# A change to a kernel

A Trainium2 kernel in Tile for eight cores. Each change is traced through the code before it is run; then its result is given, and at the end why.

## The inputs

From the reference program:

~~~python
D_MODEL = 2048
BATCH = 1
SEQ = 256
DEPTH = 2
N_META = 16
D_MIX = 2 * D_MODEL
EPS = 1e-6
POOL_WIDTH = D_MIX // 4
POOL_WINDOWS = (2, 4, 8, 16)
POOL_GROUP = POOL_WIDTH // 4
SSD_WIDTH = D_MIX // 2
SSD_HEADDIM = 64
SSD_HEADS = SSD_WIDTH // SSD_HEADDIM
SSD_GROUPS = 4
SSD_STATE = 128
SSD_CONV = 4
SSD_CHUNK = 128
SSD_CONV_DIM = SSD_WIDTH + 2 * SSD_GROUPS * SSD_STATE
ATTN_WIDTH = D_MIX // 4
ATTN_HEADDIM = 128
ATTN_HEADS = ATTN_WIDTH // ATTN_HEADDIM
ATTN_KV_HEADS = 2
IDX_HEADS = 16
IDX_HEADDIM = 64
INDEX_TOPK = 256
Q_BLOCK = 128
ROPE_THETA = 500000.0
ROPE_FRACTION = 4
SPLIT_SIZES = (POOL_WIDTH, POOL_WIDTH,
               SSD_WIDTH, SSD_CONV_DIM, SSD_HEADS,
               ATTN_HEADS * ATTN_HEADDIM,
               ATTN_KV_HEADS * ATTN_HEADDIM,
               ATTN_KV_HEADS * ATTN_HEADDIM,
               ATTN_WIDTH,
               IDX_HEADS * IDX_HEADDIM, IDX_HEADDIM, IDX_HEADS)
D_IN = sum(SPLIT_SIZES)
def setup_float32(seed: int = 0) -> dict:
    key = jax.random.key(0)
    ks = jax.random.split(key, 14)
    f = jnp.float32
    x = jax.random.normal(ks[0], (BATCH, SEQ, D_MODEL), f)
    meta_tokens = jax.random.normal(ks[1], (N_META, D_MODEL), f)
    pre_norm_w = 1.0 + 0.1 * jax.random.normal(ks[2], (DEPTH, D_MODEL), f)
    post_norm_w = 1.0 + 0.1 * jax.random.normal(ks[3], (DEPTH, D_MODEL), f)
    w_in = jax.random.normal(ks[4], (DEPTH, D_MODEL, D_IN), f) * D_MODEL ** -0.5
    pool_w = jax.random.normal(ks[5], (DEPTH, len(POOL_WINDOWS), POOL_GROUP, POOL_GROUP), f) * POOL_GROUP ** -0.5
    pool_scale = 1.0 + 0.1 * jax.random.normal(ks[6], (DEPTH, POOL_WIDTH), f)
    conv_w = jax.random.normal(ks[7], (DEPTH, SSD_CONV, SSD_CONV_DIM), f) * SSD_CONV ** -0.5
    conv_b = 0.01 * jax.random.normal(ks[8], (DEPTH, SSD_CONV_DIM), f)
    dt0 = jnp.exp(jax.random.uniform(ks[9], (DEPTH, SSD_HEADS), f)
                  * (math.log(0.1) - math.log(0.001)) + math.log(0.001))
    dt_bias = dt0 + jnp.log(-jnp.expm1(-dt0))
    a_log = jnp.log(jax.random.uniform(ks[10], (DEPTH, SSD_HEADS), f, minval=1.0, maxval=16.0))
    d_skip = 1.0 + 0.1 * jax.random.normal(ks[11], (DEPTH, SSD_HEADS), f)
    ssd_norm_w = 1.0 + 0.1 * jax.random.normal(ks[12], (DEPTH, SSD_WIDTH), f)
    w_out = jax.random.normal(ks[13], (DEPTH, D_MIX, D_MODEL), f) * D_MIX ** -0.5
    return {'x': x, 'meta_tokens': meta_tokens, 'pre_norm_w': pre_norm_w, 'post_norm_w': post_norm_w,
            'w_in': w_in, 'pool_w': pool_w, 'pool_scale': pool_scale, 'conv_w': conv_w, 'conv_b': conv_b,
            'dt_bias': dt_bias, 'a_log': a_log, 'd_skip': d_skip, 'ssd_norm_w': ssd_norm_w, 'w_out': w_out}
def setup_float32(seed=0):
    import zlib
    import numpy as np
    out = dict(_drawn_inputs(seed))
    spreads = {}
    factors = {'conv_b': 4.119}
    for name, (base, spread) in spreads.items():
        noise = np.random.default_rng([zlib.crc32(name.encode()), seed]).standard_normal(out[name].shape)
        drawn = base * np.exp(spread * noise) if base else spread * noise
        out[name] = __import__('jax').numpy.asarray(drawn.astype(out[name].dtype))
    for name, factor in factors.items():
        out[name] = (out[name] * factor).astype(out[name].dtype)
    return out
def setup_inputs():
    return {k: jnp.asarray(v).astype(jnp.bfloat16) for k, v in setup_float32(0).items()}
~~~

## The kernel

This version passes the check below. Parts that the changes do not touch are left out, as marked.

~~~python
import math
import numpy as np
import ml_dtypes
from concourse import mybir, bass
BF = mybir.dt.bfloat16
F32 = mybir.dt.float32
AF = mybir.ActivationFunctionType
OP = mybir.AluOpType
AX = mybir.AxisListType
G8 = [list(range(8))]
T = 272
TT = [(0, 128), (128, 128), (256, 16)]
D = 2048
NK = 16
NEG = -1.0e30
GONE = -3.0e38
# ... lines 17 to 27 left out
def _consts():
    t = np.arange(T)
    ident = np.eye(128, dtype=np.float32)
    ones = np.ones((128, 128), np.float32)
    pq = np.zeros((128, 128), np.float32)
# ... lines 33 to 40 left out
    dk = np.zeros((128, 128), np.float32)
    pk = np.zeros((128, 128), np.float32)
    for i in range(64):
        dk[i, i] = dk[i, 64 + i] = 1.0
    pk[:64, :64] = pi[:64, :64]
    pk[:64, 64:] = pi[:64, :64]
    delta = np.zeros((128, 34), np.float32)
# ... lines 48 to 57 left out
    def rope(rot, d, reps):
        half = rot // 2
        inv = np.power(np.float32(500000.0), -(np.arange(half, dtype=np.float32) * 2.0 / rot)).astype(np.float32)
        ang = t.astype(np.float32)[None, :] * inv[:, None]
        c = np.ones((d, T), np.float32)
        s = np.zeros((d, T), np.float32)
        c[:half] = np.cos(ang)
        c[half:rot] = np.cos(ang)
        s[:half] = np.sin(ang)
        s[half:rot] = np.sin(ang)
        return np.tile(c, (reps, 1)), np.tile(s, (reps, 1))
# ... lines 69 to 74 left out
    pcb = np.zeros((8, 128, 3 * T + 34), np.float32)
    pcf = np.zeros((8, 128, T + 128), np.float32)
# ... lines 77 to 90 left out
def kernel(tc, ins, outs):
# ... lines 92 to 106 left out
    with es:
        cpool = es.enter_context(tc.sbuf_pool(name="cpool", bufs=1))
        wpool = es.enter_context(tc.sbuf_pool(name="wpool", bufs=1))
        wk = es.enter_context(tc.sbuf_pool(name="wk", bufs=1))
# ... lines 111 to 114 left out
        def ps_mm(shape, dt=F32, name="pmm"):
            return psA.tile(shape, dt, name=name, tag="mm")
        def ps_ix(shape, dt=F32, name="pix"):
            return psI.tile(shape, dt, name=name, tag="ix")
        def ps_cv(shape, dt=F32, name="pcv"):
            return psC.tile(shape, dt, name=name, tag="cv")
        def ps_at(shape, dt=F32, name="pat"):
# ... lines 122 to 132 left out
        xpool = p0.enter_context(tc.sbuf_pool(name="xpool", bufs=1))
        paced = []
        def wdma(out_, in_, depth=3):
            i = nc.sync.dma_start(out=out_, in_=in_)
            if len(paced) >= depth:
                tc.add_manual_dep(i.ins, paced[-depth].ins.name,
                                  mybir.DependencyInfo(mybir.DependencyClass.Sync, mybir.DependencyReason.DATA), reason="pace")
# ... lines 140 to 145 stand in the diff
            nc.sync.dma_start(out=xt[0][16:128, cs], in_=ins["x"][0, 0:112, cs])
            if h == 0:
                nc.scalar.dma_start(out=idt[:], in_=id_d[:, :])
                nc.scalar.dma_start(out=pw0[:], in_=ins["pre_norm_w"][0].rearrange("(m p) -> m p", p=128))
            nc.scalar.dma_start(out=xt[0][0:16, cs], in_=ins["meta_tokens"][:, cs])
            nc.scalar.dma_start(out=xt[1][:, cs], in_=ins["x"][0, 112:240, cs])
            nc.sync.dma_start(out=xt[2][0:16, cs], in_=ins["x"][0, 240:256, cs])
        lnexp_set()
# ... lines 154 to 161 stand in the diff
        ident, ones, identf = idt[:], C("ones"), idtf[:]
        epst = cpool.tile([128, 1], F32, name="epst")
        nc.vector.memset(epst[:], EPS)
# ... lines 165 to 170 left out
        def load_w(l, name, segs, width, pieces=2):
            t = wpool.tile([128, NK, width], BF, name=f"w{l}_{name}", tag=f"w_{name}")
# ... lines 173 to 190 left out
        def load_params(l):
            q = nc.gpsimd
            pr = cpool.tile([50, 128], BF, name=f"p{l}_rows")
# ... lines 194 to 209 left out
        def prep_params(l):
            d = P[l]
            pt = ps_cv([128, 50], BF, name="ppar")
            nc.tensor.transpose(pt[:], d["rows"][:], ident[:50, :50])
            c = cpool.tile([128, 56], F32, name=f"p{l}_cols")
            nc.vector.tensor_copy(c[:, 0:50], pt[:])
            for i in range(2):
                for hh in range(2):
                    nc.vector.tensor_copy(c[hh * 64:hh * 64 + 64, 50 + i:51 + i], d["ab"][hh * 64:hh * 64 + 64, 8 + 2 * i + hh:9 + 2 * i + hh])
            d["prew"], d["postw"] = c[:, 0:16], c[:, 16:32]
            d["cw"] = [[c[:, 32 + 4 * i + k:33 + 4 * i + k] for k in range(4)] + [c[:, 44 + i:45 + i]] for i in range(3)]
            nc.vector.tensor_scalar(out=c[:, 52:55], in0=c[:, 44:47], scalar1=40.0, scalar2=None, op0=OP.add)
            d["cb40"] = [c[:, 52 + i:53 + i] for i in range(3)]
            d["sc"] = [c[:, 47 + i:48 + i] for i in range(5)]
            dg = cpool.tile([128, 3, 4, 128], BF, name=f"diag{l}", tag="diag")
            for i in (0, 1, 2):
                eng = nc.vector if l == 0 and i < 2 else nc.gpsimd
                for k in range(4):
                    eng.tensor_scalar(out=dg[:, i, k, :], in0=ident, scalar1=d["cw"][i][k], scalar2=None, op0=OP.mult)
            d["diag"] = dg
        def load_rest(l, after=None):
# ... lines 231 to 245 left out
        pcb = cpool.tile([128, 3 * T + 34], BF, name="pcb")
        pcf = cpool.tile([128, T + 128], F32, name="pcf")
# ... lines 248 to 253 left out
        def load_cols(l, nm):
            c0, n = {"iq": (sp * 128 + 9760, 128), "bc": (par * 512 + grp * 128 + 6144, 128), "pv": (sp * 128, 128),
# ... lines 256 to 271 left out
        Cq, Sq, Ci, Si = (cf[:, i * T:(i + 1) * T] for i in range(4))
        es.enter_context(tc.manual_schedule(engines={mybir.EngineType.PE, mybir.EngineType.DVE}))
        prewf = cpool.tile([128, NK], F32, name="prewf")
        pw_w = ps_mm([128, T], name="pwarm")
# ... lines 276 to 283 left out
        junk = xpool.tile([128, D], BF, name="junk")
        for i, (t0, n) in enumerate(TT):
            aord(nc.scalar.activation(junk[:n, :], xt[i][:n, :], AF.Square, accum_out=ss0[:n, i:i + 1]))
        for i, (t0, n) in enumerate(TT):
            aord(nc.scalar.activation(rs0[:n, i:i + 1], ss0[:n, i:i + 1], AF.Ln, bias=epst[:n], scale=1.0 / D))
            aord(nc.scalar.activation(rs0[:n, i:i + 1], rs0[:n, i:i + 1], AF.Exp, scale=-0.5))
        rsr = xpool.tile([128, 8, 34], F32, name="rsr0", tag="rsr")
        prr = ps_cv([128, T], name="prr")
        def first_rs():
            for i, (t0, n) in enumerate(TT):
                dr = xpool.tile([128, 128], F32, name=f"dr{i}")
                nc.vector.tensor_scalar(out=dr[:n, :n], in0=identf[:n, :n], scalar1=rs0[:n, i:i + 1], scalar2=None, op0=OP.mult)
                nc.tensor.matmul(prr[:, t0:t0 + n], lhsT=onesf[:n, :], rhs=dr[:n, :n], start=True, stop=True)
            nc.vector.tensor_copy(rsr[:].rearrange("p r f -> p (r f)"), prr[:])
# ... lines 298 to 304 stand in the diff
            for nm in ("z", "aq", "pg", "ag"):
                load_cols(0, nm)
            load_params(1)
            nc.sync.dma_start(out=xo[0][0:34, :], in_=ins["x"][0, bass.ds(34 * (sp * 7 // 8) + 18 * ((sp + 7) // 8), 34), :])
            nc.sync.dma_start(out=xo[0][34:50, :], in_=ins["meta_tokens"][:, :])
            load_rest(0)
        def load_next():
            load_small(1)
            for nm in ("iq", "bc", "pv", "x", "aq", "z", "pg", "ag"):
# ... lines 314 to 322 left out
        class Bg:
# ... lines 324 to 326 left out
            def gen(self):
                for nm, w, c0, evac in self.items:
                    ps = ps_mm([128, T], name="pproj")
# ... lines 330 to 343 left out
            def to(self, n):
                while self.n < n and self.step():
                    pass
# ... lines 347 to 350 left out
            def flush(self):
                if self.side is not None:
# ... lines 353 to 356 left out
        def sigmoid(src, bias40, nm):
            sg = wk.tile([128, T], F32, name=nm, tag="sg", bufs=2)
# ... lines 359 to 361 left out
            nc.scalar.activation(sg[:], sg[:], AF.Exp, scale=-1.0)
            return sg
        def warm(n):
# ... lines 365 to 370 stand in the diff
                urhs = lambda k: uT[:, k, :]
            else:
                urhs = lambda k: u_all[k // 8][:, :, (k % 8) * 34:(k % 8 + 1) * 34]
            rrow = rsr[:].rearrange("p r f -> p (r f)")
            p = P[l]
            Wl = W[l]
            TAGS = {"bcy_all": "big1", "osb_t": "big1", "orvp": "kv_all", "orv1": "yg", "orv2": "bcg", "ot0": "E0", "ot1": "E1", "ot2": "E2", "ot3": "E3", "hb": "ub", "sq": "sqt", "sq2": "sqt", "ysq": "sqt", "selb": "rp1", "rsg": "srs", "tp": "tp", "hp": "kv_all2", "ssr": "work0", "ss_all": "work1"}
# ... lines 378 to 413 stand in the diff
                hold["iq"] = ps
            def ev_x(i):
                def f(ps):
                    nc.vector.memset(xps[i][:, 0:3], 0.0)
# ... lines 418 to 424 stand in the diff
            def ev_gate(nm):
                def f(ps):
                    zr = wt([128, T], BF, nm + "r")
                    nc.vector.tensor_tensor(out=zr[:], in0=ps[:], in1=rrow, op=OP.mult)
                    hold[nm] = zr
                    hold[nm + "s"] = sigmoid(zr[:], c40[:], "sg" + nm)
                return f
            def ev_silu(outap, nm):
                def f(ps):
                    zr = wt([128, T], BF, nm)
                    nc.vector.tensor_tensor(out=zr[:], in0=ps[:], in1=rrow, op=OP.mult)
                    sg = sigmoid(zr[:], c40[:], "sg" + nm)
                    nc.gpsimd.tensor_tensor(out=outap, in0=zr[:], in1=sg[:], op=OP.mult)
                return f
            tiles = {"small": ("small", 0, ev_small), "iq": ("iq", 0, ev_iq), "bc": ("bc", 0, ev_x(2)), "pv": ("pv", 0, ev_pv),
# ... lines 440 to 445 stand in the diff
            end = {nm: 16 * (i + 1) for i, nm in enumerate(order)}
            S, I, B, V, X0, X1, AQ = (end[nm] for nm in ("small", "iq", "bc", "pv", "x0", "x1", "aq"))
            events = []
            def on(pos):
                def deco(f):
                    events.append((pos, len(events), f))
                    return f
                return deco
            chunks = [(0, 3), (3, 3), (6, 2)]
            Es, dws, rws, Ms, Pts = [], {}, [], [], []
            n_ = {}
# ... lines 457 to 474 stand in the diff
            @on(S + 10)
# ... lines 476 to 482 stand in the diff
                aord(nc.scalar.activation(dab[:], dtr[:], AF.Abs))
                aord(nc.scalar.activation(dab[:], dab[:], AF.Exp, scale=-1.0))
# ... lines 485 to 488 left out
            @on(S + 18)
            def _():
                dt = n_["dt"] = wt([128, 3, 4], F32, "dt")
                nc.vector.scalar_tensor_tensor(out=dt[:], in0=n_["dtr"][:], scalar=0.0, in1=n_["dab"][:], op0=OP.max, op1=OP.add)
                da = wt([128, 3, 4], F32, "da")
# ... lines 494 to 514 stand in the diff
                    o = (0, 272, 416)[i]
                    nc.scalar.activation(nd[:n, o:o + T - t0], pd[:n, t0:], AF.Relu, scale=-1.0, bias=ccol[:n, i, h:h + 1])
                nc.scalar.activation(E[:, 0:416], nd[:, 0:416], AF.Exp, scale=-1.0)
# ... lines 518 to 524 stand in the diff
                with tc.collective(replica_groups=G8, shared_outs=[qi_r[:]], sems=1, stream="b") as cc:
                    (rc,) = cc.sems
                    inc = cc.remote_dma_broadcast_einops(qi_r[:], qi[:], remote_sem=rc, rearrange="R p S f -> S p R f")
                    cc.wait_inc(rc, inc, acquire=[qi_r[:]])
                with tc.collective(replica_groups=G8, shared_outs=[kv_all[:]], sems=1, stream="a") as cc:
                    (rc,) = cc.sems
                    inc = cc.remote_dma_broadcast_einops(kv_all[:], smb[0:64, :], remote_sem=rc, repeat="R p f -> S p R f")
# ... lines 532 to 553 stand in the diff
                def _():
                    pc = ps_cv([128, T], name="pconv")
# ... lines 556 to 558 left out
                @on(c1)
                def _():
                    pc, sg = n_["pc", i]
                    nc.vector.scalar_tensor_tensor(out=outap, in0=pc[:], scalar=p["cw"][i][4], in1=sg[:], op0=OP.add, op1=OP.mult)
            conv(2, B + 6, B + 18, bcy[:, 0, :])
            conv(0, X0 + (10 if l else 24), X0 + (24 if l else 38), xs[:, 0, :])
            conv(1, X1 + (10 if l else 16), X1 + (24 if l else 30), xs[:, 1, :])
# ... lines 566 to 572 stand in the diff
                else:
                    nc.vector.tensor_scalar(out=rw[:m, :], in0=pr[:m, :], scalar1=0.0, scalar2=None, op0=OP.max)
                rws.append((rw, m, dws[h2, c]))
# ... lines 576 to 618 stand in the diff
                    (rc,) = cc.sems
                    inc = cc.remote_dma_broadcast_einops(bcy_all[:], bcy[:].rearrange("p a t -> p (a t)"), remote_sem=rc, repeat="R p f -> S p R f")
                    cc.wait_inc(rc, inc, acquire=[bcy_all[:]])
# ... lines 622 to 641 stand in the diff
                rope(n_["kT"][:], n_["kraw"][:], n_["kraw"][:], C("pq"), Cq, Sq, ps_at)
            if l == 0:
                on(I)(load_next)
                on(X1 + 90)(lambda: prep_params(1))
                on(X1 + 100)(own_residual)
            G = V + (36 if l else 30)
            @on(G)
            def _():
                bcg = n_["bcg"] = wt([128, 2, 2 * T], BF, "bcg")
                nc.vector.tensor_copy(bcg[:], n_["bcy_all"][:, bass.ds((vp // 2) * 2, 2), :])
            @on(G + 3)
            def _():
                bcg = n_["bcg"]
                Bt, Ct = bcg[:, 0, 0:T], bcg[:, 1, 0:T]
# ... lines 656 to 668 stand in the diff
                    Ms.append(M)
# ... lines 670 to 696 stand in the diff
                nc.scalar.activation(ysq[:, i, :], yg[:, i, :], AF.Square)
            for i in range(2):
                on(Q + 3 * i)(lambda i=i: ssd_out(i))
# ... lines 700 to 722 stand in the diff
                with tc.collective(replica_groups=G8, shared_outs=[mt_all[:]], sems=1, stream="a") as cc:
# ... lines 724 to 750 stand in the diff
            def _():
                for Pt, st, qn, kend in Pts:
                    nc.vector.reciprocal(st[:qn, 3:4], st[:qn, 2:3])
                    nc.vector.tensor_scalar(out=Pt[:qn, :kend], in0=Pt[:qn, :kend], scalar1=st[:qn, 3:4], scalar2=None, op0=OP.mult)
            @on(AQ + 25)
            def _():
# ... lines 757 to 767 stand in the diff
                pz = n_["pz"] = ps_cv([128, T], name="pz")
                for i in range(2):
                    nc.tensor.matmul(pz[:], lhsT=Wl["pw"][:, i, :], rhs=n_["bcg"][:, i, T:2 * T], start=i == 0, stop=i == 1)
# ... lines 771 to 777 stand in the diff
                zp = wt([128, T], BF, "pgs")
                nc.vector.scalar_tensor_tensor(out=zp[:], in0=n_["pz"][:], scalar=p["sc"][0], in1=hold["pg"][:], op0=OP.mult, op1=OP.mult)
                nc.vector.tensor_tensor(out=mix[:, 0, :], in0=zp[:], in1=hold["pgs"][:], op=OP.mult)
                for i in range(2):
                    nc.vector.scalar_tensor_tensor(out=mix[:, 1 + i, :], in0=yg[:, i, :], scalar=p["sc"][1 + i], in1=rsg[:], op0=OP.mult, op1=OP.mult)
            for pos, _i, f in sorted(events, key=lambda e: e[:2]):
                bg.to(pos)
                f()
# ... lines 786 to 792 stand in the diff
            for m in range(5):
                pre[m] = obank(m)
# ... lines 795 to 797 left out
            nc.vector.tensor_tensor(out=zo[:], in0=po_at[:], in1=hold["ag"][:], op=OP.mult)
            nc.vector.tensor_tensor(out=mix[:, 3, :], in0=zo[:], in1=hold["ags"][:], op=OP.mult)
# ... lines 800 to 803 left out
            t1 = wt([128, 16, 34], F32, "nt1")
# ... lines 805 to 817 left out
            for pc in range(4):
                for m4 in range(4):
                    m = pc * 4 + m4
                    if m in pre:
                        po_, k0 = pre[m], 3
                    else:
                        po_, k0 = obank(m), 0
# ... lines 825 to 832 left out
                with tc.collective(replica_groups=G8, shared_outs=[orv[pc]], sems=1, stream="ab"[pc % 2]) as cc:
                    (rc,) = cc.sems
                    inc = cc.remote_dma_broadcast_einops(orv[pc], osb_t[:, pc], remote_sem=rc, rearrange="R p S f -> S p R f")
                    cc.wait_inc(rc, inc, acquire=[orv[pc]])
# ... lines 837 to 858 left out
            if l == 0:
# ... lines 860 to 865 left out
                for h in range(2):
                    nc.vector.tensor_tensor(out=ub[:, h], in0=tp[:, H[h], :], in1=hp[:, H[h], :], op=OP.add)
                    with tc.collective(replica_groups=G8, shared_outs=[u_all[h][:]], sems=1, stream="ab"[h]) as cc:
                        (rc,) = cc.sems
                        inc = cc.remote_dma_broadcast_einops(u_all[h][:], ub[:, h].rearrange("p m f -> p (m f)"), remote_sem=rc, repeat="R p f -> S p R f")
                        cc.wait_inc(rc, inc, acquire=[u_all[h][:]])
# ... lines 872 to 883 left out
                with tc.collective(replica_groups=G8, shared_outs=[rsr[:]], sems=1, stream="a") as cc:
                    (rc,) = cc.sems
                    inc = cc.remote_dma_broadcast_einops(rsr[:], r2[:], remote_sem=rc, repeat="R p f -> S p R f")
                    cc.wait_inc(rc, inc, acquire=[rsr[:]])
            else:
# ... lines 889 to 899 left out
                for a in range(4):
# ... lines 901 to 908 left out
                    with tc.collective(replica_groups=G8, shared_outs=[oq[a]], sems=1, stream="ab"[a % 2]) as cc:
                        (rc,) = cc.sems
                        inc = cc.remote_dma_broadcast_einops(oq[a], ot[:], remote_sem=rc, repeat="R p f -> S p R f")
                        cc.wait_inc(rc, inc, acquire=[oq[a]])
# ... lines 913 to 915 left out
~~~

## The check

Each version is built for the chip and then run in the instruction-level simulator with its race detector on. The run must end, and the outputs must be finite and agree with the reference within bounds. A version can fail by a data race, a semaphore race, a deadlock, NaN or inf, wrong values, a read of memory that it has not written, or a refusal by the build. The simulator fills memory that was never written with NaN and refuses most reads of bytes that still belong to an earlier tile. Tile gives a tile its slot at its first write; tiles of one tag take their slots in the order in which the code first writes them, while other ready work may be reordered; a deadlock over slots is found when the kernel is built.

## Change 1, to the kernel above

~~~diff
--- before.py
+++ after.py
@@ -140,6 +140,9 @@
             paced.append(i)
         xt = [xpool.tile([128, D], BF, name=f"xt{i}", tag=f"xt{i}") for i in range(3)]
         idt = cpool.tile([128, 128], BF, name="idt")
+        wz = xpool.tile([128, T], BF, name="wz")
+        nc.vector.memset(wz[:], 0.0)
+        nc.vector.memset(xt[2][:], 0.0)
         pw0 = cpool.tile([16, 128], BF, name="pw0")
         for h in range(2):
             cs = slice(h * 1024, (h + 1) * 1024)
@@ -154,8 +157,6 @@
         idtf = cpool.tile([128, 128], F32, name="idtf")
         nc.scalar.dma_start(out=idtf[:], in_=idf_d[:, :])
         cb = cpool.tile([128, cb_np.shape[1]], BF, name="cb")
-        wz = xpool.tile([128, T], BF, name="wz")
-        nc.vector.memset(wz[:], 0.0)
         def C(n, w=None):
             o, k = off[n]
             return cb[:, o:o + (w or k)]
@@ -298,7 +299,7 @@
         def first_u(m):
             pt = ps_ix([128, T], BF, name="ptx")
             for i, (t0, n) in enumerate(TT):
-                nc.tensor.transpose(pt[:, t0:t0 + n], xt[i][:n, m * 128:(m + 1) * 128], ident[:n, :n])
+                nc.tensor.matmul(pt[:, t0:t0 + n], lhsT=xt[i][:, m * 128:(m + 1) * 128], rhs=ident[:, :n], is_transpose=True, start=True, stop=True)
             nc.vector.tensor_scalar(out=uT[:, m, :], in0=pt[:], scalar1=prewf[:, m:m + 1], scalar2=None, op0=OP.mult)
         def load_late():
             xo[0] = xpool.tile([128, D], BF, name="xo", tag="xt0")
@@ -365,6 +366,27 @@
             pw = ps_mm([128, T], name="pwarm")
             for _ in range(n):
                 nc.tensor.matmul(pw[:], lhsT=ident, rhs=cb[:, 0:T], start=True, stop=True)
+        def zp(shape, dt, name, z=None):
+            t = wk.tile(shape, dt, name=name)
+            if z is not None:
+                nc.gpsimd.memset(t[z], 0.0)
+            return t
+        ALL = slice(None)
+        smf = zp([128, 384], F32, "smf", ALL)
+        ik_all = zp([128, T], BF, "ik_all", ALL)
+        iw_r = zp([128, 8, 34], BF, "iw_r", ALL)
+        pvb = zp([128, 384], BF, "pvb", (ALL, slice(T, 384)))
+        ki2 = [zp([128, T], BF, "ki2a", slice(64, 128)), zp([128, T], BF, "ki2b", slice(0, 64))]
+        dw_p = zp([128, 6, 66], BF, "dw", ALL)
+        work_p = [zp([128, T], F32, f"work{i}", ALL if i else None) for i in range(2)]
+        selm = zp([128, 384], BF, "selm", ALL)
+        vraw = zp([128, 384], BF, "vraw", (ALL, slice(T, 384)))
+        xs_p = zp([128, 2 * T + 112], BF, "xs", (ALL, slice(2 * T, 2 * T + 112)))
+        M_p = [zp([128, 432], BF, f"M{h}", (ALL, slice(416, 432))) for h in range(4)]
+        xdt = zp([128, 3, 4, 128], BF, "xdt", ALL)
+        qT = zp([128, 384], BF, "qT", (ALL, slice(T, 384)))
+        maskT = zp([128, 3, 384], BF, "maskT", (ALL, ALL, slice(T, 384)))
+        Pt_p = [zp([128, T if q < 2 else 384], BF, f"Pt{q}", None if q < 2 else (ALL, slice(T, 384))) for q in range(3)]
         for l in range(2):
             cur[0] = l
             if l == 0:
@@ -378,36 +400,35 @@
             def wt(shape, dt, name):
                 return wk.tile(shape, dt, name=name, tag=TAGS.get(name, name))
             def rope(outap, x_, xb, perm, cc, s_, pst):
+                parts = [slice(0, 64), slice(64, 128)] if isinstance(outap, list) else [slice(0, 128)]
+                outs_ = outap if isinstance(outap, list) else [outap]
                 psw = pst([128, T], name="psw")
                 nc.tensor.matmul(psw[:], lhsT=perm, rhs=xb, start=True, stop=True)
                 t1 = wt([128, T], F32, "rp1")
                 t2 = wt([128, T], F32, "rp2")
                 nc.vector.tensor_tensor(out=t1[:], in0=x_, in1=cc, op=OP.mult)
                 nc.vector.tensor_tensor(out=t2[:], in0=psw[:], in1=s_, op=OP.mult)
-                return nc.vector.tensor_tensor(out=outap, in0=t1[:], in1=t2[:], op=OP.add)
+                for o_, q_ in zip(outs_, parts):
+                    i_ = nc.vector.tensor_tensor(out=o_, in0=t1[q_], in1=t2[q_], op=OP.add)
+                return i_
             smb = wt([128, T], BF, "smb")
-            smf = wt([128, 384], F32, "smf")
             crs = wt([128, T], F32, "crs")
             srs = wt([128, T], F32, "srs")
             iqb = wt([128, T], BF, "iqb")
             qi = wt([128, 8, 34], BF, "qi")
             kv_all = wt([64, 8, T], BF, "kv_all")
-            ik_all = wt([64, T], BF, "ik_all")
             qi_r = wt([128, 8, 34], BF, "qi_r")
-            iw_r = wt([2, 8, 34], BF, "iw_r")
             xps = [wt([128, T + 3], BF, f"xpad{i}") for i in range(3)]
-            pvb = wt([128, T], BF, "pvb")
             aqb = wt([128, T], BF, "aqb")
             zs = wt([128, 2, T], BF, "zs")
             hold = {}
             def ev_small(ps):
-                nc.vector.memset(smf[64:96, T:384], 0.0)
                 nc.vector.tensor_tensor(out=smb[:], in0=ps[:], in1=rrow, op=OP.mult)
-                with tc.collective(replica_groups=G8, shared_outs=[ik_all[:], iw_r[:]], sems=1, stream="a") as cc:
+                with tc.collective(replica_groups=G8, shared_outs=[ik_all[0:64, :], iw_r[0:2]], sems=1, stream="a") as cc:
                     (rc,) = cc.sems
-                    inc = cc.remote_dma_broadcast_einops(ik_all[:], smb[96:104, :], remote_sem=rc, repeat="R p f -> S (R p) f")
-                    inc += cc.remote_dma_broadcast_einops(iw_r[:], smb[104:106, :].rearrange("p (s f) -> p s f", s=8), remote_sem=rc, rearrange="R p S f -> S p R f")
-                    cc.wait_inc(rc, inc, acquire=[ik_all[:], iw_r[:]])
+                    inc = cc.remote_dma_broadcast_einops(ik_all[0:64, :], smb[96:104, :], remote_sem=rc, repeat="R p f -> S (R p) f")
+                    inc += cc.remote_dma_broadcast_einops(iw_r[0:2], smb[104:106, :].rearrange("p (s f) -> p s f", s=8), remote_sem=rc, rearrange="R p S f -> S p R f")
+                    cc.wait_inc(rc, inc, acquire=[ik_all[0:64, :], iw_r[0:2]])
                 nc.vector.tensor_tensor(out=smf[64:96, 0:T], in0=ps[64:96, :], in1=rrow[64:96, :], op=OP.mult)
             def ev_iq(ps):
                 nc.scalar.copy(iqb[:], ps[:])
@@ -418,7 +439,7 @@
                     nc.vector.tensor_tensor(out=xps[i][:, 3:], in0=ps[:], in1=rrow, op=OP.mult)
                 return f
             def ev_pv(ps):
-                nc.vector.tensor_tensor(out=pvb[:], in0=ps[:], in1=rrow, op=OP.mult)
+                nc.vector.tensor_tensor(out=pvb[:, :T], in0=ps[:], in1=rrow, op=OP.mult)
             def ev_aq(ps):
                 nc.scalar.copy(aqb[:], ps[:])
                 hold["aq"] = ps
@@ -440,6 +461,9 @@
                      "x0": ("x", 0, ev_x(0)), "x1": ("x", 128, ev_x(1)),
                      "z0": ("z", 0, ev_silu(zs[:, 0, :], "zr0")), "z1": ("z", 128, ev_silu(zs[:, 1, :], "zr1")), "aq": ("aq", 0, ev_aq),
                      "pg": ("pg", 0, ev_gate("pg")), "ag": ("ag", 0, ev_gate("ag"))}
+            stash = []
+            if l == 0:
+                tiles["x0"] = ("x", 0, stash.append)
             order = ["small", "iq", "bc", "pv", "x0", "x1"] if l else ["x0", "x1", "small", "iq", "bc", "pv"]
             order += ["z0", "z1", "aq", "pg", "ag"]
             bg = Bg([(nm,) + tiles[nm] for nm in order])
@@ -457,18 +481,17 @@
             scale = 128.0 ** -0.5
             U = Ut
             bcy = wt([128, 2, T], BF, "bcy")
-            xs = wt([128, 2, T], BF, "xs")
+            xs = xs_p[:, 0:2 * T].rearrange("p (j t) -> p j t", j=2)
             if l == 0:
                 triangles()
                 for m in range(NK):
                     first_u(m)
-                    if m >= 12:
-                        bg.to((m - 11) * 3)
-                prep_params(0)
+                    nc.tensor.matmul(pw_w[:, 0:128], lhsT=wz[:, 0:128], rhs=wz[:, 0:128], start=True, stop=True)
                 load_late()
-                bg.to(14)
-                first_rs()
-            @on(16)
+                on(28)(first_rs)
+                on(28)(lambda: ev_x(0)(stash[0]))
+                on(30)(lambda: prep_params(0))
+            @on(S)
             def _():
                 nc.gpsimd.tensor_tensor(out=crs[:], in0=Cq, in1=rrow, op=OP.mult)
                 nc.gpsimd.tensor_tensor(out=srs[:], in0=Sq, in1=rrow, op=OP.mult)
@@ -476,7 +499,7 @@
             def _():
                 pdt = ps_cv([128, 3, 4], name="pdt")
                 for i in range(3):
-                    nc.tensor.matmul(pdt[:, i, :], lhsT=smf[64:68, i * 128:(i + 1) * 128], rhs=identf[64:68, 64:68], start=True, stop=True)
+                    nc.tensor.matmul(pdt[:, i, :], lhsT=smf[:, i * 128:(i + 1) * 128], rhs=identf[:, 64:68], start=True, stop=True)
                 dtr = wt([128, 3, 4], F32, "dtr")
                 nc.vector.tensor_tensor(out=dtr[:], in0=pdt[:], in1=p["ab"][:, 4:8].unsqueeze(1).broadcast_to([128, 3, 4]), op=OP.add)
                 dab = wt([128, 3, 4], F32, "dab")
@@ -494,21 +517,20 @@
                 nc.vector.scalar_tensor_tensor(out=da[:], in0=dt[:], scalar=-1.0, in1=n_["Aex"][:].unsqueeze(1).broadcast_to([128, 3, 4]), op0=OP.mult, op1=OP.mult)
                 n_["dab16"] = wt([128, 3, 4], BF, "dab16")
                 nc.vector.tensor_copy(n_["dab16"][:], da[:])
-            @on(S + 36)
+            @on(S + 26)
             def _():
                 ccol = n_["ccol"] = wt([128, 3, 4], F32, "ccol")
                 pcc = ps_cv([128, 3, 4], name="pcc")
                 for b, (s0, sn) in enumerate(TT):
                     for i in range(b + 1):
-                        n = TT[i][1]
-                        nc.tensor.matmul(pcc[:sn, b, :], lhsT=U[:n, i, s0:s0 + sn], rhs=n_["dab16"][:n, i, :], start=i == 0, stop=i == b)
+                        nc.tensor.matmul(pcc[:sn, b, :], lhsT=U[:, i, s0:s0 + sn], rhs=n_["dab16"][:, i, :], start=i == 0, stop=i == b)
                 nc.vector.tensor_copy(ccol[:, 0:2, :], pcc[:, 0:2, :])
                 nc.vector.tensor_copy(ccol[:16, 2, :], pcc[:16, 2, :])
             def decay(h):
                 ccol = n_["ccol"]
                 pd = ps_cv([128, T], name="pd")
                 for i, (t0, n) in enumerate(TT):
-                    nc.tensor.matmul(pd[:, t0:], lhsT=n_["dab16"][:n, i, h:h + 1].broadcast_to([n, 128]), rhs=U[:n, i, t0:], start=i == 0, stop=i == 2)
+                    nc.tensor.matmul(pd[:, t0:], lhsT=n_["dab16"][:, i, h:h + 1].broadcast_to([128, 128]), rhs=U[:, i, t0:], start=i == 0, stop=i == 2)
                 nd = wk.tile([128, 432], F32, name=f"nd{h}", tag="nd", bufs=2)
                 E = wt([128, 432], BF, f"E{h}")
                 for i, (t0, n) in enumerate(TT):
@@ -518,7 +540,7 @@
                 nc.scalar.activation(E[:16, 416:432], nd[:16, 416:432], AF.Exp, scale=-1.0)
                 Es.append(E)
             for h in range(4):
-                on(V + 14 + 4 * h)(lambda h=h: decay(h))
+                on(S + 28 + 4 * h)(lambda h=h: decay(h))
             @on(I + 6)
             def _():
                 rope(qi[:].rearrange("p s f -> p (s f)"), hold["iq"][:], iqb[:], C("pi"), Ci, Si, ps_ix)
@@ -532,22 +554,21 @@
                     cc.wait_inc(rc, inc, acquire=[kv_all[:]])
             @on(I + 20)
             def _():
-                ki2 = n_["ki2"] = wt([128, T], BF, "ki2")
                 pk1 = ps_ix([128, T], name="pk1")
-                nc.tensor.matmul(pk1[:], lhsT=C("dk")[:64], rhs=ik_all[:], start=True, stop=True)
-                ki_done = rope(ki2[:], pk1[:], ik_all[:], C("pk")[:64], Ci, Si, ps_ix)
+                nc.tensor.matmul(pk1[:], lhsT=C("dk"), rhs=ik_all[:], start=True, stop=True)
+                ki_done = rope([ki2[0][0:64], ki2[1][64:128]], pk1[:], ik_all[:], C("pk"), Ci, Si, ps_ix)
                 if l == 1:
                     load_rest(1, ki_done)
                 pw_ = ps_ix([128, 3, 2], name="pw_")
                 wcol = wt([128, 3, 2], F32, "wcol")
                 for c, (r0, nr) in enumerate(chunks):
-                    nc.tensor.matmul(pw_[:nr * 34, c, :], lhsT=iw_r[:, r0:r0 + nr, :].rearrange("p r f -> p (r f)"), rhs=ident[0:2, 0:2], start=True, stop=True)
+                    nc.tensor.matmul(pw_[:nr * 34, c, :], lhsT=iw_r[:, r0:r0 + nr, :].rearrange("p r f -> p (r f)"), rhs=ident[:, 0:2], start=True, stop=True)
                 nc.vector.tensor_copy(wcol[:102, 0:2, :], pw_[:102, 0:2, :])
                 nc.vector.tensor_copy(wcol[:68, 2, :], pw_[:68, 2, :])
                 for h2 in range(2):
                     for c, (r0, nr) in enumerate(chunks):
-                        dw = wt([128, 34], BF, f"dw{h2}{c}")
-                        nc.gpsimd.tensor_scalar(out=dw[:nr * 34, :], in0=C("delta")[:nr * 34, :], scalar1=wcol[:nr * 34, c, h2:h2 + 1], scalar2=None, op0=OP.mult)
+                        dw = dw_p[:, 3 * h2 + c, :]
+                        nc.gpsimd.tensor_scalar(out=dw[:nr * 34, 0:34], in0=C("delta")[:nr * 34, :], scalar1=wcol[:nr * 34, c, h2:h2 + 1], scalar2=None, op0=OP.mult)
                         dws[h2, c] = dw
             def conv(i, c0, c1, outap):
                 @on(c0)
@@ -566,7 +587,7 @@
             def score(h2, c, r0, nr):
                 m = nr * 34
                 pr = ps_ix([128, T], name="pr")
-                nc.tensor.matmul(pr[:m, :], lhsT=qi_r[h2 * 64:(h2 + 1) * 64, r0:r0 + nr, :].rearrange("p r f -> p (r f)"), rhs=n_["ki2"][h2 * 64:(h2 + 1) * 64, :], start=True, stop=True)
+                nc.tensor.matmul(pr[:m, :], lhsT=qi_r[:, r0:r0 + nr, :].rearrange("p r f -> p (r f)"), rhs=ki2[h2][:], start=True, stop=True)
                 rw = wt([128, T], BF, f"rw{h2}{c}")
                 if (h2 + c) % 2:
                     nc.scalar.activation(rw[:m, :], pr[:m, :], AF.Relu)
@@ -576,43 +597,40 @@
             for h2 in range(2):
                 for c, (r0, nr) in enumerate(chunks):
                     on(I + 28 + 2 * (3 * h2 + c))(lambda a=(h2, c, r0, nr): score(*a))
-            work = [wt([34, T], F32, f"work{i}") for i in range(2)]
+            work = [w_[:34, :] for w_ in work_p]
             m8 = [wt([34, 8], F32, f"m8{i}") for i in range(2)]
             selb = wt([34, T], F32, "selb")
-            selm = wt([34, 384], BF, "selm")
             def topk_steps():
                 for i in range(TOPK // 8):
                     a, b = work[i % 2], work[(i + 1) % 2]
-                    nc.vector.max(out=m8[i % 2][:], in_=a[:])
+                    nc.vector.max(out=m8[i % 2][:], in_=a)
                     yield 1
-                    nc.vector.match_replace(out=b[:], in_to_replace=m8[i % 2][:], in_values=a[:], imm_value=GONE)
+                    nc.vector.match_replace(out=b, in_to_replace=m8[i % 2][:], in_values=a, imm_value=GONE)
                     yield 1
-                nc.vector.tensor_scalar(out=selb[:], in0=work[0][:], scalar1=-2.0e38, scalar2=NEG, op0=OP.is_gt, op1=OP.mult)
+                nc.vector.tensor_scalar(out=selb[:], in0=work[0], scalar1=-2.0e38, scalar2=NEG, op0=OP.is_gt, op1=OP.mult)
                 yield 1
-                nc.vector.tensor_tensor(out=selm[:, :T], in0=selb[:], in1=pcf[:34, :T], op=OP.min)
+                nc.vector.tensor_tensor(out=selm[:34, :T], in0=selb[:], in1=pcf[:34, :T], op=OP.min)
                 yield 1
             @on(I + 42)
             def _():
-                psc = ps_ix([34, T], name="psc")
+                psc = ps_ix([66, T], name="psc")
                 for i, (rw, m, dw) in enumerate(rws):
                     nc.tensor.matmul(psc[:], lhsT=dw[:m, :], rhs=rw[:m, :], start=i == 0, stop=i == 5)
-                nc.vector.tensor_tensor(out=work[0][:], in0=psc[:], in1=pcf[:34, :T], op=OP.add)
-                nc.vector.memset(selm[:, T:], 0.0)
+                nc.vector.tensor_tensor(out=work[0], in0=psc[:34, :], in1=pcf[:34, :T], op=OP.add)
                 bg.side = topk_steps()
                 bg.every = 3 if l else 2
             @on(V + 5)
             def _():
                 pvt_ps = ps_cv([128, 3, 128], BF, name="pvt_ps")
                 pvt = n_["pvt"] = wt([128, 3, 128], BF, "pvt")
-                for i, (t0, n) in enumerate(TT):
-                    nc.tensor.transpose(pvt_ps[:n, i, :], pvb[:, t0:t0 + n], ident)
-                nc.scalar.copy(pvt[:, 0:2, :], pvt_ps[:, 0:2, :])
-                nc.scalar.copy(pvt[:16, 2, :], pvt_ps[:16, 2, :])
+                for i in range(3):
+                    nc.tensor.transpose(pvt_ps[:, i, :], pvb[:, i * 128:(i + 1) * 128], ident)
+                nc.scalar.copy(pvt[:], pvt_ps[:])
             @on(V + 11)
             def _():
                 py = ps_cv([128, T], name="py")
                 for i, (t0, n) in enumerate(TT):
-                    nc.tensor.matmul(py[:, t0:], lhsT=n_["pvt"][:n, i, :], rhs=pcb[:n, i * T + t0:(i + 1) * T], start=i == 0, stop=i == 2)
+                    nc.tensor.matmul(py[:, t0:], lhsT=n_["pvt"][:, i, :], rhs=pcb[:, i * T + t0:(i + 1) * T], start=i == 0, stop=i == 2)
                 nc.scalar.copy(bcy[:, 1, :], py[:])
                 bcy_all = n_["bcy_all"] = wt([128, 8, 2 * T], BF, "bcy_all")
                 with tc.collective(replica_groups=G8, shared_outs=[bcy_all[:]], sems=1, stream="b") as cc:
@@ -622,20 +640,18 @@
             @on(I + 52)
             def _():
                 kraw = n_["kraw"] = wt([128, T], BF, "kraw")
-                vraw = n_["vraw"] = wt([64, 2, T], BF, "vraw")
                 kv4 = (gp // 4) * 4
                 nc.gpsimd.tensor_copy(kraw[0:64, :], kv_all[:, bass.ds(kv4, 1), :].rearrange("p a t -> p (a t)"))
                 nc.gpsimd.tensor_copy(kraw[64:128, :], kv_all[:, bass.ds(kv4 + 1, 1), :].rearrange("p a t -> p (a t)"))
-                nc.gpsimd.tensor_copy(vraw[:], kv_all[:, bass.ds(kv4 + 2, 2), :])
+                nc.gpsimd.tensor_copy(vraw[0:64, :T], kv_all[:, bass.ds(kv4 + 2, 1), :].rearrange("p a t -> p (a t)"))
+                nc.gpsimd.tensor_copy(vraw[64:128, :T], kv_all[:, bass.ds(kv4 + 3, 1), :].rearrange("p a t -> p (a t)"))
             @on(I + 64)
             def _():
                 vt = n_["vt"] = wt([128, 3, 128], BF, "vt")
                 pv = ps_at([128, 3, 128], BF, name="pv")
-                for i, (t0, n) in enumerate(TT):
-                    for j in range(2):
-                        nc.tensor.transpose(pv[:n, i, j * 64:(j + 1) * 64], n_["vraw"][:, j, t0:t0 + n], ident[:64, :64])
-                nc.scalar.copy(vt[:, 0:2, :], pv[:, 0:2, :])
-                nc.scalar.copy(vt[:16, 2, :], pv[:16, 2, :])
+                for i in range(3):
+                    nc.tensor.transpose(pv[:, i, :], vraw[:, i * 128:(i + 1) * 128], ident)
+                nc.scalar.copy(vt[:], pv[:])
             @on(I + 70)
             def _():
                 n_["kT"] = wt([128, T], BF, "kT")
@@ -656,13 +672,13 @@
                 gps = ps_cv([128, 432], name="gps")
                 nc.tensor.matmul(gps[:, 0:272], lhsT=Bt[:, 0:128], rhs=Ct, start=True, stop=True)
                 nc.tensor.matmul(gps[:, 272:416], lhsT=Bt[:, 128:256], rhs=Ct[:, 128:272], start=True, stop=True)
-                nc.tensor.matmul(gps[:16, 416:432], lhsT=Bt[:, 256:272], rhs=Ct[:, 256:272], start=True, stop=True)
+                nc.tensor.matmul(gps[:, 416:432], lhsT=bcg[:, 0, 256:384], rhs=Ct[:, 256:272], start=True, stop=True)
                 gmk = wt([128, 432], BF, "gmk")
                 nc.vector.tensor_tensor(out=gmk[:, 0:272], in0=gps[:, 0:272], in1=Ut[:, 0, :], op=OP.mult)
                 nc.vector.tensor_tensor(out=gmk[:, 272:416], in0=gps[:, 272:416], in1=Ut[:, 1, 128:272], op=OP.mult)
                 nc.vector.tensor_tensor(out=gmk[:16, 416:432], in0=gps[:16, 416:432], in1=Ut[:16, 2, 256:272], op=OP.mult)
                 for h in range(4):
-                    M = wt([128, 432], BF, f"M{h}")
+                    M = M_p[h]
                     eng = nc.vector if h < 3 else nc.gpsimd
                     eng.tensor_tensor(out=M[:, 0:416], in0=Es[h][:, 0:416], in1=gmk[:, 0:416], op=OP.mult)
                     eng.tensor_tensor(out=M[:16, 416:432], in0=Es[h][:16, 416:432], in1=gmk[:16, 416:432], op=OP.mult)
@@ -670,27 +686,23 @@
             Q = max(G + 20, X1 + 36)
             @on(max(Q - 8, X1 + 28))
             def _():
-                xdt = n_["xdt"] = wt([128, 3, 256], BF, "xdt")
                 px = ps_cv([128, 3, 256], BF, name="px")
-                for i, (t0, n) in enumerate(TT):
+                for i in range(3):
                     for j in range(2):
-                        nc.tensor.transpose(px[:n, i, j * 128:(j + 1) * 128], xs[:, j, t0:t0 + n], ident)
-                for n, a, b in ((128, 0, 2), (16, 2, 3)):
-                    nc.vector.tensor_tensor(out=xdt[:n, a:b, :].rearrange("p i (h c) -> p (i h) c", h=4), in0=px[:n, a:b, :].rearrange("p i (h c) -> p (i h) c", h=4),
-                                            in1=n_["dt"][:n, a:b, :].rearrange("p i h -> p (i h)").unsqueeze(2).broadcast_to([n, 4 * (b - a), 64]), op=OP.mult)
+                        nc.tensor.transpose(px[:, i, j * 128:(j + 1) * 128], xs_p[:, j * T + i * 128:j * T + (i + 1) * 128], ident)
+                for hh in range(2):
+                    nc.vector.tensor_tensor(out=xdt[:, :, hh::2, hh * 64:hh * 64 + 64], in0=px[:].rearrange("p i (h c) -> p i h c", h=4)[:, :, hh::2, :],
+                                            in1=n_["dt"][:, :, hh::2].unsqueeze(3).broadcast_to([128, 3, 2, 64]), op=OP.mult)
             yg = wt([128, 2, T], F32, "yg")
             ysq = wt([128, 2, T], BF, "ysq")
             def ssd_out(i):
                 pyd = ps_cv([128, T], name="pyd")
-                xdt = n_["xdt"]
                 for hh in range(2):
                     h = 2 * i + hh
-                    o = pyd[hh * 64:(hh + 1) * 64, :]
                     M = Ms[h]
-                    c0 = h * 64
-                    nc.tensor.matmul(o, lhsT=xdt[:, 0, c0:c0 + 64], rhs=M[:, 0:272], start=True, stop=False)
-                    nc.tensor.matmul(o[:, 128:272], lhsT=xdt[:, 1, c0:c0 + 64], rhs=M[:, 272:416], start=False, stop=False)
-                    nc.tensor.matmul(o[:, 256:272], lhsT=xdt[:16, 2, c0:c0 + 64], rhs=M[:16, 416:432], start=False, stop=True)
+                    nc.tensor.matmul(pyd[:], lhsT=xdt[:, 0, h, :], rhs=M[:, 0:272], start=hh == 0, stop=False)
+                    nc.tensor.matmul(pyd[:, 128:272], lhsT=xdt[:, 1, h, :], rhs=M[:, 272:416], start=False, stop=False)
+                    nc.tensor.matmul(pyd[:, 256:272], lhsT=xdt[:, 2, h, :], rhs=M[:, 416:432], start=False, stop=hh == 1)
                 nc.vector.scalar_tensor_tensor(out=yg[:, i, :], in0=xs[:, i, :], scalar=p["sc"][3 + i], in1=pyd[:], op0=OP.mult, op1=OP.add)
             def ssd_gate(i):
                 nc.vector.tensor_tensor(out=yg[:, i, :], in0=yg[:, i, :], in1=zs[:, i, :], op=OP.mult)
@@ -700,23 +712,22 @@
                 on(Q + 5 + 3 * i)(lambda i=i: ssd_gate(i))
             @on(Q + 14)
             def _():
-                pss = ps_cv([1, T], name="pss")
+                pss = ps_cv([128, T], name="pss")
                 for i in range(2):
-                    nc.tensor.matmul(pss[:], lhsT=ones[:, 0:1], rhs=ysq[:, i, :], start=i == 0, stop=i == 1)
-                ssr = wt([1, T], F32, "ssr")
-                nc.vector.tensor_copy(ssr[:], pss[:])
-                ss_all = n_["ss_all"] = wt([8, T], F32, "ss_all")
-                with tc.collective(replica_groups=G8, shared_outs=[ss_all[:]], sems=1, stream="b") as cc:
+                    nc.tensor.matmul(pss[:], lhsT=ones, rhs=ysq[:, i, :], start=i == 0, stop=i == 1)
+                ssr, ss_all = work_p[0][0:1, :], work_p[1][0:8, :]
+                nc.vector.tensor_copy(ssr, pss[0:1, :])
+                with tc.collective(replica_groups=G8, shared_outs=[ss_all], sems=1, stream="b") as cc:
                     (rc,) = cc.sems
-                    inc = cc.remote_dma_broadcast_einops(ss_all[:], ssr[:], remote_sem=rc, repeat="R p f -> S (R p) f")
-                    cc.wait_inc(rc, inc, acquire=[ss_all[:]])
+                    inc = cc.remote_dma_broadcast_einops(ss_all, ssr, remote_sem=rc, repeat="R p f -> S (R p) f")
+                    cc.wait_inc(rc, inc, acquire=[ss_all])
             K = I + 42 + (54 if l else 36)
             @on(K)
             def _():
                 bg.flush()
-                pms = ps_ix([128, 3, 34], BF, name="pms")
+                pms = ps_ix([128, 3, 34], name="pms")
                 for i in range(3):
-                    nc.tensor.transpose(pms[:, i, :], selm[:, i * 128:(i + 1) * 128], ident[:34, :34])
+                    nc.tensor.matmul(pms[:, i, :], lhsT=selm[:, i * 128:(i + 1) * 128], rhs=ident[:, :34], start=True, stop=True)
                 mts = wt([128, 102], BF, "mts")
                 nc.vector.tensor_copy(mts[:], pms[:].rearrange("p a b -> p (a b)"))
                 mt_all = wt([128, 8, 102], BF, "mt_all")
@@ -724,27 +735,25 @@
                     (rc,) = cc.sems
                     inc = cc.remote_dma_broadcast_einops(mt_all[:], mts[:], remote_sem=rc, repeat="R p f -> S p R f")
                     cc.wait_inc(rc, inc, acquire=[mt_all[:]])
-                maskT = wt([128, 3, 8, 34], BF, "maskT")
-                nc.gpsimd.tensor_copy(maskT[:], mt_all[:].rearrange("p r (k j) -> p k r j", k=3))
-                n_["maskT"] = maskT[:].rearrange("p k r j -> p k (r j)")
+                nc.gpsimd.tensor_copy(maskT[:, :, 0:T].rearrange("p k (r j) -> p k r j", r=8), mt_all[:].rearrange("p r (k j) -> p k r j", k=3))
             PT = wt([128, 3, T], BF, "PT")
             @on(AQ + 4)
             def _():
-                n_["qT"] = wt([128, T], BF, "qT")
-                rope(n_["qT"][:], hold["aq"][:], aqb[:], C("pq"), crs[:], srs[:], ps_at)
+                rope(qT[:, :T], hold["aq"][:], aqb[:], C("pq"), crs[:], srs[:], ps_at)
             @on(AQ + 12)
             def _():
                 for qt, (q0, qn) in enumerate(TT):
                     kend = q0 + qn
                     pl = ps_ix([128, T], name="pl")
-                    nc.tensor.matmul(pl[:qn, :kend], lhsT=n_["qT"][:, q0:q0 + qn], rhs=n_["kT"][:, :kend], start=True, stop=False)
+                    nc.tensor.matmul(pl[:, :kend], lhsT=qT[:, q0:q0 + 128], rhs=n_["kT"][:, :kend], start=True, stop=False)
                     for kt in range(qt + 1):
                         k0, kn = TT[kt]
-                        nc.tensor.matmul(pl[:qn, k0:k0 + kn], lhsT=n_["maskT"][:kn, kt, q0:q0 + qn], rhs=ident[:kn, :kn], start=False, stop=kt == qt)
+                        nc.tensor.matmul(pl[:, k0:k0 + kn], lhsT=maskT[:, kt, q0:q0 + 128], rhs=ident[:, :kn], start=False, stop=kt == qt)
+                    qn = 128
                     st = wt([128, 4], F32, f"st{qt}")
                     nc.vector.tensor_reduce(out=st[:qn, 0:1], in_=pl[:qn, :kend], axis=AX.X, op=OP.max)
                     nc.vector.tensor_scalar(out=st[:qn, 1:2], in0=st[:qn, 0:1], scalar1=-scale, scalar2=None, op0=OP.mult)
-                    Pt = wt([128, T], BF, f"Pt{qt}")
+                    Pt = Pt_p[qt]
                     nc.scalar.activation(Pt[:qn, :kend], pl[:qn, :kend], AF.Exp, bias=st[:qn, 1:2], scale=scale, accum_out=st[:qn, 2:3])
                     Pts.append((Pt, st, qn, kend))
             @on(AQ + 20)
@@ -757,11 +766,10 @@
                 ptp = ps_at([128, 3, T], BF, name="ptp")
                 for qt, (q0, qn) in enumerate(TT):
                     for kt in range(qt + 1):
-                        k0, kn = TT[kt]
-                        nc.tensor.transpose(ptp[:kn, kt, q0:q0 + qn], Pts[qt][0][:qn, k0:k0 + kn], ident[:qn, :qn])
+                        nc.tensor.matmul(ptp[:, kt, q0:q0 + qn], lhsT=Pts[qt][0][:, kt * 128:(kt + 1) * 128], rhs=ident[:, :qn], is_transpose=True, start=True, stop=True)
                 nc.vector.tensor_copy(PT[:, 0, :], ptp[:, 0, :])
                 nc.vector.tensor_copy(PT[:, 1, 128:], ptp[:, 1, 128:])
-                nc.vector.tensor_copy(PT[:16, 2, 256:], ptp[:16, 2, 256:])
+                nc.vector.tensor_copy(PT[:, 2, 256:], ptp[:, 2, 256:])
             mix = wt([128, 4, T], BF, "mix")
             @on(AQ + 18)
             def _():
@@ -771,7 +779,7 @@
             @on(AQ + 27)
             def _():
                 prs = ps_cv([128, T], name="prs")
-                nc.tensor.matmul(prs[:], lhsT=pcf[:8, T:T + 128], rhs=n_["ss_all"][:], start=True, stop=True)
+                nc.tensor.matmul(prs[:], lhsT=pcf[:, T:T + 128], rhs=work_p[1][:], start=True, stop=True)
                 rsg = wt([128, T], F32, "rsg")
                 aord(nc.scalar.activation(rsg[:], prs[:], AF.Ln, bias=epst[:], scale=1.0 / 512))
                 aord(nc.scalar.activation(rsg[:], rsg[:], AF.Exp, scale=-0.5))
@@ -786,7 +794,7 @@
             bg.to(176)
             po_at = ps_at([128, T], name="po")
             for kt, (k0, kn) in enumerate(TT):
-                nc.tensor.matmul(po_at[:, k0:], lhsT=n_["vt"][:kn, kt, :], rhs=PT[:kn, kt, k0:], start=kt == 0, stop=kt == 2)
+                nc.tensor.matmul(po_at[:, k0:], lhsT=n_["vt"][:, kt, :], rhs=PT[:, kt, k0:], start=kt == 0, stop=kt == 2)
             def obank(m):
                 return (ps_mm if m % 5 in (0, 2) else ps_ix)([128, T], name="pout")
             pre = {}
~~~

### Trace

1. Hunks in order.
 - `wz` memset moves up and `xt[2]` is memset.
 - `first_u` becomes a K=128 `is_transpose` matmul.
 - The `zp` tiles are made once in `wk`: `smf`, `ik_all`, `iw_r`, `pvb`, `ki2`, `dw_p`, `work_p`, `selm`, `vraw`, `xs_p`, `M_p`, `xdt`, `qT`, `maskT`, `Pt_p`.
 - `rope` accepts a list of outputs; `ev_small` and `ev_pv` write slices.
 - Layer 0's `x0` evacuation is stashed. `first_rs`, that evacuation and `prep_params(0)` become events at 28, 28 and 30, and `crs`/`srs` move from 16 to `S`.
 - `pcc` moves to S+26 and `decay` to S+28.
 - The matmuls of the dt, index, pool, value, SSD, mask, logits, PT, norm and output parts go to full K or full M.

2. Positions. Layer 0: X0=16, X1=32, S=48, I=64, B=80, V=96, AQ=144. Layer 1: S=16, I=32, B=48, V=64, X0=80, X1=96, AQ=144.

3. Can `stash[0]` be empty at 28? `bg.to(28)` runs 28 steps and `x0` owns the first 16, so the append comes before. At 28 the sort key `(pos, index)` puts `first_rs` first, so `rsr` is written before `ev_x(0)` multiplies by `rrow`. The `x1` evacuation at 32 also follows, as do `crs`/`srs` at 48. Closed.

4. Do the held `mm` banks cycle? `x0` holds one bank up to 28 while `x1` fills a second; `small` starts at 32, after the release. The tail holds `pre[0]` and `pre[2]`, both `ps_mm`, at once, so two slots exist. `pw_w` has its last write in the m loop, before `x0` begins. No cycle.

5. `cv` banks in layer 0: `prr` 28, `ppar` 30, conv 0 40–54, conv 1 48–62, `pdt` 58, `pcc` 74, `pd` 76, 80, 84 and 88, conv 2 86–98, `pvt_ps` 101. At most two are live, and unchanged conv 0 and conv 1 already overlap. In layer 1, `pd` runs 44 to 56 and conv 2 54–66: again two. Closed.

6. Is `prep_params(0)` too late? The first reader of `d["diag"]` is conv 0 at 40; `d["cw"]` and `d["sc"]` are read later. `load_late` now precedes it, but `load_params(1)` uses names that carry `l`. `xo[0]` takes tag `xt0` after the `first_u` reads. Holds.

7. `first_u`, trip i=2: K=128 over `xt[2]`, rows 16–127 zero from the memset and rows 0–15 from the two DMAs, with `rhs=ident[:, :16]`. The output is [128, 16] in columns 256:272. `xt[0]` and `xt[1]` are filled on all 128 rows. The Trainium skill's TensorE page gives a transpose as `in.T @ identity`, so the narrow identity selects rows 0–15.

8. dt part. `smf` is zero everywhere, then rows 64–95 columns 0:272 are written; `identf[:, 64:68]` selects rows 64–67. Columns 272:384 give zero plus the bias, so `dt` and `dab16` rows 16–127 of block 2 are finite but not zero. They meet `U[:, 2, 256:272]` rows 16–127 in `pcc` and `decay`. Are those rows written and zero? `triangles()` and `Ut` are left out. For a causal triangle row p stands for position 256+p, above every column for p ≥ 16, so zero is the natural content; no printed line shows a fault. This stays a residual risk.

9. Index part. `ik_all` rows 64–127 are zero and rows 0–63 come from the collective; `dk` and `pk` are zero there too. `iw_r` rows 2–127 are zero, against `ident[:, 0:2]`. `rope` writes `ki2[0][0:64]` and `ki2[1][64:128]`, the other halves being zero, so full-K `score` keeps each head separate. `dw_p` index `3*h2+c` runs 0 to 5, columns 34:66 zero; `psc` rows 34–65 are not read.

10. Are persistent tiles safe across layers? A second-layer collective writes `ik_all[0:64]` again. Its local readers were traced on the same tile, and `shared_outs` carries the slice, so the overlap is known; the gpsimd memset is ordered the same way.

11. `work_p[1]` as `ss_all`: K is 142 in layer 0 and Q+14 is 160; in layer 1, 128 and 146. `bg.flush()` ends the top-k first. `prs` now reads all 128 rows: 0–7 statistics, 8–33 top-k remains such as -3e38, 34–127 zero from the memset. These are finite; `pcf` starts from `np.zeros`, and rows past 8 of its last 128 columns have their fill in left-out lines. The old `[:8]` read fits a fill confined to those rows. `work_p[0]` has no memset, but only rows 0–33 are used, written before.

12. Pool and values. `pvb` and `vraw` have zero columns 272:384, so `pvt` and `vt` block 2 rows 16–127 are zero. The pool matmul then meets finite `pcb`. `vraw[64:128]` takes `kv4 + 3`, which lands in output columns 64:128, as j=1 did.

13. SSD. `bcg[:, 0, 256:384]` lies inside 544 written columns; the extra `gps` rows are unused. `xs_p` is 656 wide: j=0 i=2 reads 256:384, into the written second half; j=1 i=2 reads 528:656, the zero tail. Conv 1 ends at 62 or 120, before `px` at 138 or 124. `xdt` is zero outside its head's half: head 0 in columns 0:64, head 1 in 64:128. `pyd` starts once at hh=0 over all 272 columns, and hh=1 accumulates zeros into the other half. `M` rows 16–127 of 416:432 are zero, so `xdt` pad rows drop out.

14. Attention, trip qt=2: `qT[:, 256:384]` and `maskT[:, kt, 256:384]` have zero pads, so extra rows of `pl` are 0, the exponent is 1 and the reciprocal finite. `Pt2` columns 272:384 are zero, so transposing kt=2 gives keys 16–127 as zero and `ident[:, :16]` drops the extra queries. Trips 0 and 1 read `Pt` columns below 128 and 256, all written. `PT[:, 2, 256:]` is copied in full, so the output matmul reads no unwritten byte.

15. `pms` turns F32 with a plain matmul, and `mts` casts to BF; three starts in one bank clear bits, not data, as the PSUM page states, and nothing accumulates.

16. Space. `xdt` adds 1536 bytes, `maskT` 672, `ki2` 544, the rest a few hundred each, less `vraw`'s saving: about 3.5 KiB. The total cannot be formed.

17. Weighing. Every padded operand has a printed writer, except `Ut` rows 16–127 and `pcf` rows 8–127 of the last columns, whose fills are left out. The riskiest new access is `work_p[1][:]` in `prs`; the memset under `ALL if i else None` and the flush at K close it. The forecast is a pass.

Verdict before the run: it passes the check (chance of passing: 79 in 100).

### Result

The version passed the check.

## Why change 1 passed

A near version read memory that it had not written, or went out of bounds:

~~~text
concourse.bass_interp.WorkerFailure: Worker process crashed during simulation: 1 (exit code 1), 2 (exit code 1), 3 (exit code 1), 4 (exit code 1), 5 (exit code 1), 6 (exit code 1), 7 (exit code 1), 8 (exit code 1)
Worker 1 raised RuntimeError: Attempt to read data for sbuf tensor rsr0_236 (id: 33) accessed memory that's uninitialized
(The other workers' errors are in this exception's `raised`, and on stderr.)
~~~

From that version to this one:

~~~diff
--- before.py
+++ after.py
@@ -462,4 +462,7 @@
                      "z0": ("z", 0, ev_silu(zs[:, 0, :], "zr0")), "z1": ("z", 128, ev_silu(zs[:, 1, :], "zr1")), "aq": ("aq", 0, ev_aq),
                      "pg": ("pg", 0, ev_gate("pg")), "ag": ("ag", 0, ev_gate("ag"))}
+            stash = []
+            if l == 0:
+                tiles["x0"] = ("x", 0, stash.append)
             order = ["small", "iq", "bc", "pv", "x0", "x1"] if l else ["x0", "x1", "small", "iq", "bc", "pv"]
             order += ["z0", "z1", "aq", "pg", "ag"]
@@ -487,4 +490,5 @@
                 load_late()
                 on(28)(first_rs)
+                on(28)(lambda: ev_x(0)(stash[0]))
                 on(30)(lambda: prep_params(0))
             @on(S)
~~~

The change postpones `first_rs`, which writes `rsr`, to `on(28)(first_rs)`. In layer 0 `order` starts with `x0`, whose sixteen steps end at position 16, so its evacuation would run before position 28. The original `ev_x(0)` multiplies `ps` by `rrow`, a view of `rsr`. The lines `tiles["x0"] = ("x", 0, stash.append)` and `on(28)(lambda: ev_x(0)(stash[0]))` keep this right: the PSUM tile is only kept at 16, and the multiply runs at 28. Events are sorted by `e[:2]`, and `first_rs` is registered first, so it comes earlier at the same position. `x1` ends at 32, after both.

The near version has `on(28)(first_rs)` without these lines. Its message names `rsr0_236` as uninitialized; `rsr` is the tile made with `name="rsr0"`, and the two versions differ only in the stash lines. The stash lines move only the `x0` evacuation, and the version with them passed, so the reader was that evacuation, traced before the write. The check and the message give one rule, that a version can fail by a read of memory that it has not written. A dependency is taken from earlier accesses in the traced code, so a later write gives the earlier read nothing to wait for.

The padded operands pass for a separate reason: the `zp` memsets, the full-width copies such as `nc.scalar.copy(pvt[:], pvt_ps[:])`, and the zeroed `xt[2]` supply most of the added rows. The added rows of `Ut`, `pcf`, `pcb` and `cb` are filled or loaded in left-out lines.

On a chip. No chip run of this version is shown, and a pass in the simulator leaves that open.

The trace in hindsight. The forecast was right. Step 3 decided it: stash at 16, `first_rs` before the multiply at 28, `x1` at 32. Step 17 names `work_p[1][:]` as riskiest instead of this place. Step 13 calls columns 528:656 of `xs_p` "the zero tail"; 528:544 hold written values and only 544:656 is zero, which does no harm. Step 14's "extra rows of `pl` are 0" holds, since that step speaks of qt=2. Step 16 says "about 3.5 KiB"; `xdt` adds 1536 bytes, `maskT` 672 and `ki2` 544, 2752 together. With `dw_p` 384, `pvb`, `xs_p`, `qT` and `Pt2` 224 each, and `vraw` minus 320, it is 3712 bytes before any slot padding, about 3.6 KiB. Steps 8 and 11 rested on left-out fills of `Ut` and `pcf`; step 4 inferred the slot count. Step 17's list of exceptions is too short: rows 16–127 of `pcb`'s third block and rows 64–127 of `dk` and `pk` in `cb` are newly read too, and the lines that load those tiles are left out. The pass settles in the simulator that those rows were written and the values within bounds, and in the build that no slot cycle exists.

To carry over. When a producer is moved to a later event position, list every evacuation and event whose position comes before it, and every evacuation at that same position, and check that each one reading the producer's tile is moved behind it, with ties between events resolved by registration order.
